# A change to a kernel

A Trainium2 kernel in raw Bass. Each change is traced through the code before it is run; then its result is given, and at the end why.

## The inputs

From the reference program:

~~~python
D_MODEL = 2048
BATCH = 1
SEQ = 256
DEPTH = 1
CHUNK = 64
Q_BLOCK = 128
ROPE_THETA = 10000.0
EPS = 1e-6
MIX_WIDTH = D_MODEL
HEAD_DIM = 128
A_WIDTH = MIX_WIDTH // 2
B_WIDTH = MIX_WIDTH - A_WIDTH
A_HEADS = A_WIDTH // HEAD_DIM
B_HEADS = B_WIDTH // HEAD_DIM
IDX_HEADS = 16
IDX_DIM = 64
TOPK_MAX = 256
SPLITS = (A_WIDTH, A_WIDTH, A_WIDTH, A_WIDTH, IDX_HEADS * IDX_DIM, IDX_DIM, IDX_HEADS,
          B_WIDTH, B_WIDTH, B_WIDTH, B_WIDTH)
N_IN = sum(SPLITS)
DEPTH_2 = 2
N_A = DEPTH_2 // 2
N_B = DEPTH_2 - N_A
POOL_WINDOWS = (2, 4, 8, 16)
N_POOL_GROUPS = len(POOL_WINDOWS)
POOL_GROUP = D_MODEL // N_POOL_GROUPS
N_DIFF_HEADS = D_MODEL // 256
DIFF_HEAD_DIM = D_MODEL // N_DIFF_HEADS // 2
V_HEAD_DIM = 2 * DIFF_HEAD_DIM
ROT_DIM = DIFF_HEAD_DIM // 4
ROPE_THETA_2 = 500000.0
D_FF = -(-8 * D_MODEL // (3 * 256)) * 256
_drawn_inputs = setup_inputs
def setup_inputs(seed=0):
    out = dict(first_inputs(seed))
    for name, value in second_inputs(seed + 1).items():
        if name != "x":
            out[name + "_2"] = value
    return out
def setup_inputs(seed=0):
    import zlib
    import numpy as np
    out = dict(_drawn_inputs(seed))
    spreads = {}
    factors = {'norm_g': 6.629,
     'q_norm_g': 8.0,
     'k_norm_g': 8.0,
     'idx_k_norm_g': 8.0,
     'hgrn_lb_logits': 8.0,
     'hgrn_norm_g': 27.035,
     'lambda_k1_2': 200.0,
     'lambda_k2_2': 200.0,
     'norm_mix_pre_2': 8.0,
     'norm_mix_post_2': 8.0,
     'norm_ffn_pre_2': 6.196,
     'norm_ffn_post_2': 8.0,
     'pool_scale_2': 6.328,
     'kv_norm_2': 8.0,
     'subln_gain_2': 38.973,
     'lambda_q1_2': 8.0}
    for name, (base, spread) in spreads.items():
        noise = np.random.default_rng([zlib.crc32(name.encode()), seed]).standard_normal(out[name].shape)
        drawn = base * np.exp(spread * noise) if base else spread * noise
        out[name] = jnp.asarray(drawn.astype(out[name].dtype))
    for name, factor in factors.items():
        out[name] = (out[name] * factor).astype(out[name].dtype)
    return out
~~~

## The kernel

This version passes the check below. Parts that the changes do not touch are left out, as marked.

~~~python
import numpy as np
import concourse.bass as bass
from concourse import mybir
F32 = mybir.dt.float32
F32R = mybir.dt.float32r
I32 = mybir.dt.int32
ALU = mybir.AluOpType
ACT = mybir.ActivationFunctionType
AX = mybir.AxisListType
P = 128
D = 2048
KT = D // P
T = 256
TT = T // P
HALF = 512
GW = 2 * HALF
SEG = 1024
IDX_D, IDX_H = 64, 16
SMALL = IDX_D + IDX_H
HEADS, HD = 8, 128
# ... lines 21 to 34 left out
RING = 5
HI_SLOTS = 4
SLAB = 2048
# ... lines 38 to 64 left out
class Stage:
    def __init__(self, name, groups, slabs, kt, halves, width, tiles, src, lhs, cols=SLAB, gain=None, k0=0):
        self.name, self.groups, self.slabs, self.kt = name, groups, slabs, kt
        self.halves, self.width, self.tiles = halves, width, tiles
        self.src = src
# ... lines 70 to 73 left out
    def bank(self, t, n):
        return TT * t + n
    def k(self, s, kk):
        return self.k0 + s * self.kt + kk
def build(nc, t_in, out):
    KB = 1024
    base = 8448
    def at(name, shape, kb, dtype=F32):
        return nc.alloc_sbuf_tensor_at(name, shape, dtype, offset=base + int(kb * KB))
    sem = nc.alloc_semaphore
# ... lines 84 to 96 left out
    proj = at("proj", [P, 9, TT, SEG], G0)
    I_Q, A_Q, A_K, A_V, A_G, R_F, R_Q, R_I, R_G = 0, 1, 2, 3, 4, 5, 6, 0, 8
    def slot(i):
        return G0 + 8 * i
    xn0 = at("xn0", [P, TT, D], slot(5))
# ... lines 102 to 110 stand in the diff
    gate_raw = [at(f"gate_raw{i}", [P, SLAB], kb) for i, kb in enumerate((G0 + 79, X1, X0, slot(8), slot(6)))]
    qiT = at("qiT", [P, IDX_H // 2, T], X0)
    relu = at("relu", [P, 2, 2, T], X1)
    sq_out = at("sq_out", [P, SEG], X1 + 4)
    turn_c = at("turn_c", [P, 2, TT, HD], slot(7) + 4)
    turn_s = at("turn_s", [P, 2, TT, HD], slot(7) + 6)
# ... lines 117 to 167 left out
    gcols = at("gcols", [P, 8, KT], S0 + 0.5)
# ... lines 169 to 177 left out
    ones = at("ones", [P, P], S0 + 6.5)
    rows2 = at("rows2", [2 * KT, P], S0 + 7)
    rstd, c_col, lb_col = stats[:, 12:14], at("c_col", [P, KT], S0 + 6.3125), at("lb_col", [P, 2 * HEADS], S0 + 6.375)
    gs, sh = at("gs", [P, KT], S0 + 6.4375), at("sh", [P, KT], S0 + 7.5)
# ... lines 182 to 188 left out
    N_MIX, N_POOL, N_FFN0, N_KV, N_Q, N_FFN1, B_SHIFT, B_SCALE = range(8)
    acc = nc.alloc_psum_tensor("acc", [P, 4, HALF], F32)
    wk = nc.alloc_psum_tensor("wk", [P, 4, HALF], F32)
    def wide(w, cols0, s0=0):
        def src(g, s, part):
# ... lines 194 to 198 left out
    ada_w, w_in = t_in["ada_w"][0], t_in["w_in"][0]
    R0 = 5 * SEG + SMALL
    FIRST = [4 * SEG, 0, SEG, 2 * SEG, 3 * SEG, R0 + SEG]
    FIRST_SEGS = (I_Q, A_Q, A_K, A_V, A_G, R_F)
# ... lines 203 to 221 left out
    S = Stage
    st_q1 = S("quarter1", 3, 2, 2, 2, HALF, 2, wide(w_in, FIRST), h)
    st_q2 = S("quarter2", 3, 2, 2, 2, HALF, 2, wide(w_in, FIRST, 2), h, k0=KT // 4)
    st_first = S("first", 3, 4, 2, 2, HALF, 2, wide(w_in, FIRST[3:]), h)
    st_second = S("second", 6, 4, 2, 2, HALF, 2, wide(w_in, FIRST, 4), h, k0=KT // 2)
# ... lines 227 to 236 left out
    slabs = [(st, g, s) for st in (st_q1, st_q2, st_first) for g in range(st.groups) for s in range(st.slabs)]
    slabs += [(st_second, 0, s) for s in range(4)] + [(st_small, 0, s) for s in range(2)]
    slabs += [(st_second, g, s) for g in range(1, 6) for s in range(4)]
    for st in (st_rest, st_out, st_pool, st_gu[0], st_down[0], st_k, st_q, st_v, st_o, st_gu[1], st_down[1]):
        slabs += [(st, g, s) for g in range(st.groups) for s in range(st.slabs)]
# ... lines 242 to 249 stand in the diff
    GATE_IN = (2, 1, 3, 1, 2, 3, 2, 3, 0, 4, 0, 4, 0, 3, 3, 0)
# ... lines 251 to 260 stand in the diff
        return m
    def gain_k(m, kk):
        st, g, s = slabs[m]
        return 4 * (2 * g + s) + kk if st is st_pool else 2 * s + kk
    def ada_slot(a):
        if a < 4:
            return raw[:, 1 + a]
        if a < N_QUARTER:
            return early_raw[a - 4]
        if a in (11, 12):
            return early_raw[a - 9]
        return ada_raw[ada_ring(a)] if a < N_MOD else gate_raw[GATE_IN[a - N_MOD]]
    def ada_wait(eng, a):
        if a < 4:
            eng.wait_ge(raw_landed[1 + a], 32)
        elif a < N_QUARTER:
            eng.wait_ge(early_landed[a - 4], 32)
        elif a in (11, 12):
            eng.wait_ge(early_landed[a - 9], 64)
        elif a < 11:
            eng.wait_ge(quarter_landed[a - 8], 32)
        elif a < N_MOD:
            eng.wait_ge(ada_landed[ada_ring(a)], 32 * (1 + (a - 13) // 3))
        else:
# ... lines 285 to 291 stand in the diff
        if s == 0 or st is st_pool:
            for t in range(st.tiles):
                for n in ([s] if st is st_pool else range(st.halves)):
                    b = st.bank(t, n)
                    use[st.name, g, b] = used[b]
                    used[b] += 1
                    ends = (t == 1) if st is st_pool else (t == st.tiles - 1 and n == st.halves - 1)
# ... lines 299 to 301 left out
    raw_landed = [sem(f"raw_landed{r}") for r in range(RING)]
    early_landed = [sem(f"early_landed{i}") for i in range(4)]
# ... lines 304 to 307 left out
    ada_added, ada_turned, mod_ready = sem("ada_added"), sem("ada_turned"), sem("mod_ready")
    hi_made = sem("hi_made")
    slab_split = sem("slab_split")
# ... lines 311 to 316 stand in the diff
    gate_b_in, pool_in, post0_in, diff_in, post1_in = (
        sem(n) for n in ("gate_b_in", "pool_in", "post0_in", "diff_in", "post1_in"))
    vec_step, pool_step = sem("vec_step"), sem("pool_step")
    i_turned, small_turned, ik_squares, ik_turned = (
        sem(n) for n in ("i_turned", "small_turned", "ik_squares", "ik_turned"))
    head_squares, head_turned, heads_scaled, k_scaled, small_out = (
        sem(n) for n in ("head_squares", "head_turned", "heads_scaled", "k_scaled", "small_out"))
# ... lines 324 to 328 left out
    x_half, x_back = sem("x_half"), sem("x_back")
    m_rstd_ready = sem("m_rstd_ready")
# ... lines 331 to 337 stand in the diff
    stored = sem("stored")
    lb_ready, lb_exp, lb_out, ag_silu = sem("lb_ready"), sem("lb_exp"), sem("lb_out"), sem("ag_silu")
# ... lines 340 to 344 left out
        sem(n) for n in ("r_turned", "r_act", "r_forget", "r_keep", "r_log"))
# ... lines 346 to 379 left out
    K_FILLS, Q_FILLS, SCORES, TURNS, NORMS = 10, 1, 3, 5, 13
    D_VALUES_AT = {11: (0, 1), 12: (2,), 13: (3,)}
    def fills_at(stage, n):
        first = (K_FILLS, Q_FILLS)[stage]
# ... lines 384 to 396 left out
    def free_at(st, g, t, n):
        b = st.bank(t, n)
        return acc_free[b], use[st.name, g, b] + 1
    def bank_wait(eng, st, g, t, n):
        b = st.bank(t, n)
        if (st.name, g, b) in done_no:
            eng.wait_ge(acc_done[b], done_no[st.name, g, b])
        elif st is st_pool:
# ... lines 405 to 419 stand in the diff
    def _(sp):
        def const(name, dst):
            a, w = CONSTS[name]
            sp.dma_start(dst, t_in["consts"][:, a:a + w]).then_inc(consts_in, 16)
        const("ident", ident[:])
        sp.dma_start(rows2[0:KT, :], t_in["c"][0].rearrange("(k p) -> k p", p=P)).then_inc(rows_in, 16)
        sp.dma_start(rows2[KT:2 * KT, :], t_in["hgrn_lb_logits"].rearrange("a (k p) -> (a k) p", p=P)).then_inc(rows_in, 16)
        def wait_summed(a):
            if a in PE_ADA:
                sp.wait_ge(ada_taken, PE_ADA.index(a) + 1)
            else:
                sp.wait_ge(ada_added, added(a + 1))
        def ada_fetch(a, landed):
            for part in range(2):
# ... lines 434 to 457 stand in the diff
                sp.wait_ge(slab_used, m - RING + 1)
            for part in range(2):
                src, (a, b), how = st.src(g, s, part)
                if how is None:
                    dst = raw[:, r, a:b]
                elif how == "part":
                    dst = raw[:, r, :].rearrange("p (k h n) -> p k h n", k=2, h=2)[:, :, part, :]
                else:
                    dst = raw[:, r, a:b].rearrange("p (k n) -> p k n", n=how)
                sp.dma_start(dst, src).then_inc(raw_landed[r], 16)
        for t in range(TT):
            for half in range(2):
                c = slice(half * GW, (half + 1) * GW)
                sp.wait_ge((x_half, x_ready)[half], 6 + t + 1)
                sp.dma_start(out[0, t * P:(t + 1) * P, c], x[:, t, c]).then_inc(stored, 16)
        sp.wait_ge(stored, 16 * 2 * TT)
    @block.tensor
    def _(pe):
        def product(st, g, s, tokens=range(TT), between=None):
# ... lines 477 to 479 left out
            if st.lhs is gt:
                pe.wait_ge(g_ready, 2 * FG * (st is st_down[1]) + s + 1)
            w_hi, w_lo = hi[:, m % HI_SLOTS], lo[:, place(m) % RING]
            if st is st_small:
                pe.wait_ge(h_ready, k_end)
                if s == 0:
                    pe.wait_ge(acc_free[0], use[st.name, g, 0])
                o = acc[0:SMALL, 0, 0:T]
                for kk in range(st.kt):
                    k, c = st.k(s, kk), slice(kk * SMALL, (kk + 1) * SMALL)
                    pe.matmul(o, w_hi[:, c], h_hi[:, :, k, :], start=k == 0, stop=False)
                    pe.matmul(o, w_lo[:, c], h_hi[:, :, k, :], start=False, stop=False)
                    mm = pe.matmul(o, w_hi[:, c], h_lo[:, :, k, :], start=False, stop=k == KT - 1)
                mm.then_inc(slab_used, 1)
                return
            for t in tokens:
                if st.lhs is not gt:
                    pe.wait_ge(h_ready, h_needed(st, k_end, t))
# ... lines 498 to 504 stand in the diff
                    for kk in range(st.kt):
                        if between and kk == 0 and n == 1 and st is not st_pool:
                            between()
                        if between and kk == 2:
                            between()
                        if st is st_pool:
                            k, first, last, a = (2 * g + s) * 4 + kk, kk == 0, kk == 3, kk * HALF
# ... lines 512 to 522 stand in the diff
                    elif last:
                        mm.then_inc(acc_done[b], 1)
        def run(st):
            for g in range(st.groups):
                for s in range(st.slabs):
# ... lines 528 to 542 left out
        def first_products(st, turn, banks_read=None, between=None):
# ... lines 544 to 568 left out
        def skewed_end(st, g, between, ahead=2):
            last = range(st.slabs - ahead, st.slabs)
# ... lines 571 to 574 left out
        def skewed_start(st, turn, turned=2):
# ... lines 576 to 588 left out
        pe.wait_ge(consts_in, 16)
        pe.wait_ge(rows_in, 16 * 2)
        pe.transpose(acc[:, 1, 0:2 * KT], rows2[:], ident[0:2 * KT, 0:2 * KT]).then_inc(rows_turned, 1)
# ... lines 592 to 599 stand in the diff
        def turn_xn(i):
            for kk in range(2):
                for t in range(TT):
# ... lines 603 to 643 stand in the diff
        fills.append([ik2[:, t, :] for t in range(TT)])
        for seg in (A_Q, A_K):
            for hp in range(4):
                fills.append([proj[:, seg, t, hh * HD:(hh + 1) * HD] for hh in (2 * hp, 2 * hp + 1) for t in range(TT)])
# ... lines 648 to 653 left out
        def i_scores(j):
            t, pair = j // 8, j % 8
# ... lines 656 to 701 left out
        def r_fill(i):
            seg, hp = (R_F if i < 4 else R_Q), i % 4
            bank = 2 + i % 2 if i < 4 else i % 4
# ... lines 705 to 726 left out
        def r_add(chunks, quad):
            last = 2 * chunks[-1] + quad
            if last < 4:
                pe.wait_ge(r_masked, last + 1)
            else:
                pe.wait_ge(r_state, last - 3)
# ... lines 733 to 740 left out
        def r_sum(i):
# ... lines 742 to 746 left out
            for c in range(4):
                hd = 4 * quad + c
                for half in range(2):
# ... lines 750 to 753 left out
                    ins = pe.matmul(wk[half * 64:half * 64 + 64, i, c * P:(c + 1) * P], r_qs[:, hd, tok:tok + 64],
                                    r_st[n - 1][:, hd, :], start=False, stop=True, skip_group_check=True)
            ins.then_inc(r_summed, 1)
        for m in range(N_FRONT):
            if m == 5:
                product(*slabs[m], (0,))
                second_columns()
                product(*slabs[m], (1,))
# ... lines 762 to 769 stand in the diff
                    ins = pe.transpose(wk[:, 0, t * P:t * P + SMALL], kiT[0:SMALL, t * P:(t + 1) * P],
                                       ident[0:SMALL, 0:SMALL])
# ... lines 772 to 830 left out
        def gate_rows(s):
            if number["out", 0, s] != T_GATE:
                return
            pe.wait_ge(ada_added, added(N_ADA))
# ... lines 835 to 846 left out
        def pool_turn(i):
# ... lines 848 to 851 left out
            for kk in range(4):
# ... lines 853 to 855 left out
                else:
                    pe.matmul(wk[:, i % 4, c:c + P], x_block(k, 1), bands[:, q, 1, P:T], start=kk == 0, stop=False,
                              skip_group_check=True)
# ... lines 859 to 915 left out
        def d_fill(i):
# ... lines 917 to 923 left out
            for c, (hd, t) in enumerate([(hd, t) for hd in (2 * hp, 2 * hp + 1) for t in range(TT)]):
                if i < 8:
                    src = kv[:, hd // 8, t, (hd % 8) * HD:(hd % 8 + 1) * HD]
                else:
                    src = q2[:, t, hd * HD:(hd + 1) * HD]
# ... lines 929 to 996 left out
    def _(act):
        made = [0]
        def conv(m):
            st = slabs[m][0]
            r = place(m) % RING
            act.wait_ge(raw_landed[r], 32 * (m // RING + (2 if r else 1)))
# ... lines 1003 to 1016 left out
        def run(st, evac, post=None):
# ... lines 1018 to 1024 left out
        def split(j, first, last):
            for i in range(first, last):
                t, q = FILLS_OF[j][i]
                act.wait_ge(turned, 8 * j + i + 1)
                dst = ho_hi if j == 5 and q < 2 else h_hi
                act.activation(dst[:, t, 4 * q:4 * q + 4, :], wk[:, i % 4, :].rearrange("p (k c) -> p k c", k=4), ACT.Copy
                               ).then_inc(h_hi_made, 1)
        def split_first(j, st):
            split(j, 0, 4)
            conv_to(number[st.name, 0, 2])
            split(j, 4, 6)
            conv_to(number[st.name, 0, 3])
# ... lines 1037 to 1043 stand in the diff
                src = xnT[:, :, k, :]
                act.activation(h_raw[:, k % 4].rearrange("p (t c) -> p t c", t=TT), src, ACT.Identity,
                               bias=sh[:, k:k + 1], scale=gs[:, k:k + 1])
                act.activation(h_hi[:, :, k, :], src, ACT.Identity,
                               bias=sh[:, k:k + 1], scale=gs[:, k:k + 1]).then_inc(h_hi_made, 1)
# ... lines 1049 to 1061 left out
        act.activation(c_col[:], c_col[:], ACT.Silu).then_inc(c_silu, 1)
# ... lines 1063 to 1067 left out
        for t in range(TT):
            act.activation(xn0[:, t], x[:, t], ACT.Copy, scale=rstd[:, t:t + 1]).then_inc(xn_ready, 1)
        def park(i):
            act.wait_ge(turned, i + 1)
            act.activation(xnT[:, :, 2 * i:2 * i + 2, :], wk[:, i % 4, :].rearrange("p (k t c) -> p t k c", k=2, t=TT), ACT.Copy
                           ).then_inc(xn_parked, 1)
# ... lines 1074 to 1082 left out
        def seg_evac(st, g, seg, func=ACT.Copy):
            for t in range(TT):
                for n in range(2):
# ... lines 1086 to 1091 stand in the diff
        turned_to = [(qiT, 2 * b2) for b2 in range(4)] + [(None, 0)] + [(qT, 2 * hp) for hp in range(4)] + \
                    [(kT, 2 * hp) for hp in range(4)]
        def a_fill_out(i):
            act.wait_ge(a_turned, i + 1)
            d, b = turned_to[i]
            dst = kiT[:] if d is None else d[:, b:b + 2, :].rearrange("p a t -> p (a t)")
            act.activation(dst, wk[:, 2 + i % 2, 0:dst.shape[1]], ACT.Copy).then_inc(a_out_act, 1)
# ... lines 1099 to 1112 left out
        def a_pts(j):
# ... lines 1114 to 1117 left out
            if t == 0:
                src = wk[:, 2, :].rearrange("p (e k q) -> p e k q", e=2, k=2)[:, :, 0, :]
                dst = probsT[:, hp].rearrange("p (e k) q -> p e k q", e=2)[:, :, 0, :]
            else:
                src = wk[:, 2, :]
                dst = probsT[:, hp].rearrange("p c q -> p (c q)")
            act.activation(dst, src, ACT.Copy).then_inc(a_pT, 1)
        def r_fill_out(i):
            hp = i % 4
            act.wait_ge(r_turned, i + 1)
            dst = (r_k if i < 4 else r_qs)[:, 2 * hp:2 * hp + 2, :].rearrange("p a t -> p (a t)")
            act.activation(dst, wk[:, 2 + i % 2 if i < 4 else i % 4, :], ACT.Sigmoid if i < 4 else ACT.Silu).then_inc(r_act, 1)
        def head_sums(seg, t):
            first = 16 * (seg == A_K) + 8 * t
            seg_wait(act, st_second, 1 + (seg == A_K))
            if first:
                act.wait_ge(head_squares, first)
            for hd in range(HEADS):
                act.activation(sq_out[:, hd * HD:(hd + 1) * HD], proj[:, seg, t, hd * HD:(hd + 1) * HD], ACT.Square,
                               accum_out=head_sq[:, first + hd:first + hd + 1]).then_inc(head_squares, 1)
        def k_scale(t):
            act.wait_ge(heads_scaled, 1)
            for hd in range(HEADS):
                v, c = proj[:, A_K, t, hd * HD:(hd + 1) * HD], 16 + 8 * t + hd
                act.activation(v, v, ACT.Copy, scale=head_rstd[:, c:c + 1]).then_inc(k_scaled, 1)
# ... lines 1143 to 1154 stand in the diff
                    seg_evac(st, g, REST_SEGS[g], ACT.Silu if g == 2 else ACT.Copy)
            if m < N_FRONT - 1:
                conv_to(m + 3)
# ... lines 1158 to 1168 left out
            if m == T_AG:
                seg_wait(act, st_second, 4)
                act.activation(proj[:, A_G], proj[:, A_G], ACT.Silu).then_inc(ag_silu, 1)
# ... lines 1172 to 1348 left out
        def k_evac(g, st=st_k, g0=0):
            for t in range(TT):
                b = st.bank(t, 0)
                bank_wait(act, st, g, t, 0)
                act.activation(kv[:, g0 + g, t, 0:HALF], acc[:, b, :], ACT.Copy, scale=rstd[:, t:t + 1]
                               ).then_inc(acc_free[b], 1)
        run(st_k, k_evac)
        def q_evac(g):
            for t in range(TT):
                bank_wait(act, st_q, g, t, 0)
                act.activation(q2[:, t, g * GW:g * GW + HALF], acc[:, st_q.bank(t, 0), :], ACT.Copy,
                               scale=rstd[:, t:t + 1]).then_inc(acc_free[st_q.bank(t, 0)], 1)
# ... lines 1361 to 1376 left out
        def d_fills_out(stage, n):
            for i in fills_at(stage, n):
                if i % 2 == 0:
                    act.wait_ge(d_turned, i + 1)
                    hp = i % 8
                    act.activation((k2T, q2T)[stage][:, 2 * hp:2 * hp + 2, :].rearrange("p a t -> p (a t)"),
                                   wk[:, i % 4, :], ACT.Copy).then_inc(d_out_act, 1)
# ... lines 1384 to 1418 left out
    def _(vec):
        steps = [0]
        made, ada_next = [0], [0]
        def step(ins):
            steps[0] += 1
            ins.then_inc(vec_step, 1)
            vec.wait_ge(vec_step, steps[0])
        def ada(a):
# ... lines 1427 to 1435 stand in the diff
                    vec.wait_ge(ada_added, added(a) + kk)
                    ins = vec.scalar_tensor_tensor(out=dst[:], in0=src, scalar=c_col[:, k:k + 1], in1=dst[:],
                                                   op0=ALU.mult, op1=ALU.add)
                ins.then_inc(ada_added, 1)
# ... lines 1440 to 1444 left out
        def conv(m):
# ... lines 1446 to 1449 left out
            for kk in range(n):
                c, k = slice(kk * w, (kk + 1) * w), gain_k(m, kk)
                vec.wait_ge(hi_made, 2 * m + 2 * kk // n + 1)
# ... lines 1453 to 1463 left out
        def run(st, evac, post=None):
# ... lines 1465 to 1492 left out
        def split_first(j, st, between=None):
# ... lines 1494 to 1500 left out
        def split_modulated(i):
            vec.wait_ge(h_hi_made, 2 * i + 2)
# ... lines 1503 to 1519 stand in the diff
            rsqrt(rstd[:], stats[:, 0:2], D, stats[:, 4:6], stats[:, 6:8])
            vec.sem_inc(rstd_ready, 1)
        vec.wait_ge(rows_turned, 1)
        vec.tensor_copy(c_col[:], acc[:, 1, 0:KT]).then_inc(cols_out, 1)
        step(vec.tensor_copy(lb_col[:], acc[:, 1, KT:2 * KT]))
# ... lines 1525 to 1531 stand in the diff
        vec.wait_ge(x0_squares, TT)
# ... lines 1533 to 1544 stand in the diff
        conv_to(2)
        def tables():
            vec.wait_ge(xn_ready, TT)
# ... lines 1548 to 1567 left out
            vec.tensor_scalar(A[1], A[3], -1.0, float(np.pi / 2), ALU.mult, ALU.add).then_inc(angles_ready, 1)
# ... lines 1569 to 1575 left out
        def lower():
# ... lines 1577 to 1580 left out
            vec.tensor_scalar(omlb, lb, -1.0, 1.0, ALU.mult, ALU.add).then_inc(lb_out, 1)
# ... lines 1582 to 1587 left out
        def i_sum(j):
            t, pair = j // 8, j % 8
# ... lines 1590 to 1672 left out
        def rope_index(v, a, b, heads, t, last):
# ... lines 1674 to 1681 left out
            vec.tensor_tensor(v[:, :, 1, :], a[:, :, 1, :], b[:, :, 0, :], ALU.add).then_inc(last, 1)
# ... lines 1683 to 1694 left out
        def rope_heads(seg, t):
# ... lines 1696 to 1702 left out
            vec.tensor_tensor(v, a, b, ALU.add).then_inc(head_turned, 1)
            vec.wait_ge(head_turned, 2 * i + t + 1)
        def head_scales():
            rsqrt(head_rstd[:], head_sq[:], HD, head_t1[:], head_t2[:])
# ... lines 1707 to 1713 stand in the diff
                        o = proj[:, FIRST_SEGS[g], t, n * HALF:(n + 1) * HALF]
                        bank_wait(vec, st, g, t, n)
                        vec.tensor_tensor(o, acc[:, b, :], o, ALU.add).then_inc(acc_free[b], 1)
# ... lines 1717 to 1722 left out
            if m in T_IROPE:
# ... lines 1724 to 1726 left out
                else:
                    seg_wait(vec, st_second, 0)
# ... lines 1729 to 1740 left out
                head_scales()
            if m == T_LB:
                bounds()
# ... lines 1744 to 1752 stand in the diff
                split_modulated(i + 1)
            if m == T_IFILL:
# ... lines 1755 to 1964 left out
        def k_evac(g, st=st_k, g0=0):
# ... lines 1966 to 2021 left out
        def lam_gains():
            vec.wait_ge(diff_in, 16 * 7)
            step(vec.tensor_tensor(lam4[:, 0:2, :], lam4[:, 0:2, :], lam4[:, 2:4, :], ALU.mult))
            vec.tensor_reduce(lam_s, lam4[:, 0:2, :], AX.X, ALU.add).then_inc(lam_sums, 1)
# ... lines 2026 to 2056 left out
        for t in range(TT):
# ... lines 2058 to 2060 left out
            vec.wait_ge(acc_free[2 * t + 1], use["down1", 1, 2 * t + 1] + 1)
# ... lines 2062 to 2064 left out
    def _(pool):
        steps = [0]
        def step(ins):
            steps[0] += 1
            ins.then_inc(pool_step, 1)
            pool.wait_ge(pool_step, steps[0])
        def early_rows():
            for name, dst in (("inv_freq", inv_freq), ("chunk_causal", chunk_causal), ("chunk_start", chunk_start)):
                a, w = CONSTS[name]
                pool.dma_start(dst[:], t_in["consts"][:, a:a + w]).then_inc(phase_in, 16)
            pool.dma_start(pos_i[:], t_in["positions"].rearrange("b (t p) -> p (b t)", p=P),
                           allow_slow_non_contiguous=True).then_inc(pos_in, 16)
            for name, dst in (("q_norm_g", qn_g), ("k_norm_g", kn_g), ("idx_k_norm_g", ik_g), ("hgrn_norm_g", rn_g)):
                pool.dma_start(dst[:], t_in[name][0:1, :].to_broadcast([P, dst.shape[1]])).then_inc(bc_in, 16)
        for a in range(13, N_MOD):
            pool.wait_ge(ada_added, added(a - 4 if a < N_START else a - 2))
            for part in range(2):
                src, dst = ada_part(a, part)
                pool.dma_start(dst, src).then_inc(ada_landed[ada_ring(a)], 16)
# ... lines 2084 to 2090 stand in the diff
            pool.wait_ge(sem, value)
            for part in range(2):
                src, dst = ada_part(N_MOD + i, part)
                pool.dma_start(dst, src).then_inc(gate_landed[GATE_IN[i]], 16)
        for i, before in enumerate((N_MOD - 3, N_MOD - 2, N_MOD - 1, N_MOD + 1, N_MOD, N_MOD + 2, N_MOD + 4, N_MOD + 5)):
            gate_slab(i, ada_added, added(before + 1))
# ... lines 2097 to 2099 left out
        pool.dma_start(gate[0:1, GW:D], t_in["ada_b"][0:1, 2 * D + GW:3 * D]).then_inc(gate_b_in, 16)
# ... lines 2101 to 2114 left out
        pool.dma_start(pscale[:], t_in["pool_scale_2"][0:1, :].to_broadcast([P, D])).then_inc(pool_in, 16)
        pool.dma_start(gain_g[:], t_in["norm_mix_post_2"][0:1, :].to_broadcast([P, D])).then_inc(pool_in, 16)
# ... lines 2117 to 2123 left out
        pool.dma_start(gain_a[:], t_in["norm_ffn_post_2"][0:1, :].to_broadcast([P, D])).then_inc(post0_in, 16)
        pool.wait_ge(x_ready, 4)
        for name, dst in (("causal", causal[:]), ("rope2", rope2[:].rearrange("p t f -> p (t f)"))):
            a, w = CONSTS[name]
            pool.dma_start(dst, t_in["consts"][:, a:a + w]).then_inc(diff_in, 16)
# ... lines 2129 to 2132 left out
        for buf, rotated, st in ((kv, k2_rotated, st_k), (q2, q2_rotated, st_q)):
            for g in range(2):
                seg_wait(pool, st, g)
                for t in range(TT):
                    part = kv[:, g, t, :] if buf is kv else q2[:, t, g * GW:(g + 1) * GW]
# ... lines 2138 to 2149 left out
        pool.dma_start(gain_g[:], t_in["norm_mix_post_2"][1:2, :].to_broadcast([P, D])).then_inc(mix1_in, 16)
        pool.wait_ge(slab_used, number["gu1", FG - 1, 7] + 1)
        pool.dma_start(gain_a[:], t_in["norm_ffn_post_2"][1:2, :].to_broadcast([P, D])).then_inc(post1_in, 16)
# ... lines 2153 to 2171 left out
~~~

## The check

Each version is built for the chip and then run in the instruction-level simulator with its race detector on. The run must end, and the outputs must be finite and agree with the reference within bounds. A version can fail by a data race, a semaphore race, a deadlock, NaN or inf, wrong values, a read of memory that it has not written, or a refusal by the build. The simulator fills memory that was never written with NaN and refuses most reads of bytes that still belong to an earlier tile.

## Change 1, to the kernel above

~~~diff
--- before.py
+++ after.py
@@ -102,9 +102,7 @@
     tmp1 = at("tmp1", [P, SEG], G0 + 79)
     tmp2 = at("tmp2", [P, SEG], G0 + 83)
     gate = at("gate", [P, D], slot(7))
-    quarter_sum = at("quarter_sum", [P, 4, HALF], slot(7))
-    ada_sum = [quarter_sum[:, 0], quarter_sum[:, 1], quarter_sum[:, 2], quarter_sum[:, 3], tmp1, tmp2,
-               gate[:, 0:GW], gate[:, GW:D]]
+    ada_sum = [gate[:, 0:GW], gate[:, GW:D], tmp1, tmp2, gate[:, 0:GW], gate[:, GW:D]]
     ang = at("ang", [P, 4, TT * 96], X1)
     ada_raw = [at("ada_raw0", [P, SLAB], slot(8)), at("ada_raw1", [P, SLAB], X0), at("ada_raw2", [P, SLAB], X1)]
     early_raw = [at(f"early_raw{i}", [P, SLAB], slot(1 + i)) for i in range(4)]
@@ -242,8 +240,7 @@
     number = {(st.name, g, s): m for m, (st, g, s) in enumerate(slabs)}
     N_SLABS = len(slabs)
     N_FRONT = number["out", 0, 0]
-    ADA_COLS = (0, D, HALF, D + HALF, GW, D + GW, 2 * D, 2 * D + GW)
-    ADA_END = (4, 8, 12, 16, 24, 32, 40, 48)
+    ADA_COLS = (0, HALF, GW, D + GW, 2 * D, 2 * D + GW)
     N_ADA, N_MOD, N_QUARTER, N_START = 48, 32, 8, 16
     PE_ADA = (1, 3)
     GATE_AT = (24, 25, 26, 27, 28, 30, 32, 33, 47, 49, 52, 54, 55, 66, 68, 72)
@@ -251,10 +248,6 @@
     def ada_until(m):
         gates = sum(t <= m for t in GATE_AT)
         return N_MOD + gates if gates else (7, 8, 9, 11, 13, 14, 16)[m] if m < 7 else min(N_START + m - 7, N_MOD)
-    def ada_block(a):
-        return a // 4 if a < N_START else 4 + (a - N_START) // 8
-    def ada_rows(a):
-        return range(4 * (a % 4), 4 * (a % 4) + 4) if a < N_START else range(2 * (a % 8), 2 * (a % 8) + 2)
     def ada_ring(a):
         return (a - 8) % 3 if a < 11 else (a - 13) % 3
     def place(m):
@@ -285,7 +278,7 @@
             i = a - N_MOD
             eng.wait_ge(gate_landed[GATE_IN[i]], 32 * (GATE_IN[:i].count(GATE_IN[i]) + 1))
     def added(a):
-        return sum(len(ada_rows(i)) for i in range(a) if i not in PE_ADA)
+        return 2 * (a - sum(p < a for p in PE_ADA))
     use, done_no = {}, {}
     used, signalled = [0] * 4, [0] * 4
     for st, g, s in slabs:
@@ -311,6 +304,7 @@
     slab_used = sem("slab_used")
     acc_done = [sem(f"acc_done{b}") for b in range(4)]
     acc_free = [sem(f"acc_free{b}") for b in range(4)]
+    acc_loaded = [sem(f"acc_loaded{b}") for b in range(4)]
     consts_in, rows_in, gains_in, x_in, pos_in, bc_in, phase_in = (
         sem(n) for n in ("consts_in", "rows_in", "gains_in", "x_in", "pos_in", "bc_in", "phase_in"))
     m_gained = sem("m_gained")
@@ -331,7 +325,7 @@
     x_piece = sem("x_piece")
     bands_ready, pool_rstd = sem("bands_ready"), sem("pool_rstd")
     rstd_ready = sem("rstd_ready")
-    xn_parked = sem("xn_parked")
+    xn_parked, gains_out = sem("xn_parked"), sem("gains_out")
     turned, h_hi_made, h_ready = sem("turned"), sem("h_hi_made"), sem("h_ready")
     g_turned, g_hi_made, g_ready = sem("g_turned"), sem("g_hi_made"), sem("g_ready")
     m_squares = sem("m_squares")
@@ -405,15 +399,18 @@
             eng.wait_ge(slab_used, number[st.name, g, n] + 1)
         else:
             eng.wait_ge(slab_used, number[st.name, g, st.slabs - 1] + 1)
+    LOADED = [("quarter2", 1), ("quarter2", 2), ("second", 2), ("second", 3)]
     def seg_wait(eng, st, g):
         for t in range(st.tiles):
             for n in range(st.halves):
                 eng.wait_ge(*free_at(st, g, t, n))
     def ada_part(a, part):
-        n = len(ada_rows(a)) // 2
-        k, c = ada_rows(a)[n * part], ADA_COLS[ada_block(a)]
-        src = ada_w[k * P:(k + n) * P, c:c + GW // n].rearrange("(k p) n -> p k n", p=P)
-        return src, ada_slot(a)[:, part * GW:(part + 1) * GW].rearrange("p (k n) -> p k n", k=n)
+        k, c = 2 * (a % 8) + part, ADA_COLS[a // 8]
+        dst = ada_slot(a)[:, part * GW:(part + 1) * GW]
+        if a >= N_START:
+            return ada_w[k * P:(k + 1) * P, c:c + GW], dst
+        both = ada_w[k * P:(k + 1) * P, 0:2 * D].rearrange("p (e n) -> p e n", e=2)
+        return both[:, :, c:c + HALF], dst.rearrange("p (e n) -> p e n", e=2)
     block = nc.Block()
     block.__enter__()
     @block.sync
@@ -434,24 +431,38 @@
                 src, dst = ada_part(a, part)
                 sp.dma_start(dst, src).then_inc(landed, 16)
         for a in range(4):
+            if a >= 2:
+                ada_wait(sp, a - 2)
             ada_fetch(a, raw_landed[1 + a])
         for a in range(4, N_QUARTER - 1):
+            ada_wait(sp, a - 2)
             ada_fetch(a, early_landed[a - 4])
+        ada_wait(sp, 5)
         for m in range(N_SLABS):
             st, g, s = slabs[m]
             r = place(m) % RING
             if m == 1:
+                ada_wait(sp, 6)
                 ada_fetch(N_QUARTER - 1, early_landed[3])
+                sp.wait_ge(raw_landed[0], 32)
             if m == 2:
+                ada_wait(sp, N_QUARTER - 1)
                 ada_fetch(8, quarter_landed[0])
+                sp.wait_ge(raw_landed[1], 64)
             if m == 3:
+                ada_wait(sp, 8)
                 for a in (9, 10):
                     sp.wait_ge(xn_ready, a - 8)
                     ada_fetch(a, quarter_landed[a - 8])
+                    sp.wait_ge(raw_landed[2], 64)
+                ada_wait(sp, 9)
             if m == 4:
+                ada_wait(sp, 10)
                 for a in (11, 12):
                     sp.wait_ge(ada_added, added(a - 4))
                     ada_fetch(a, early_landed[a - 9])
+                    sp.wait_ge(raw_landed[3], 64)
+                ada_wait(sp, 11)
             if 1 <= m < RING:
                 wait_summed(m - 1)
             elif m:
@@ -498,7 +509,9 @@
                 for n in ([s] if st is st_pool else range(st.halves)):
                     b = st.bank(t, n)
                     if m == 0:
-                        pe.wait_ge(mod_ready, (1, 2, 2, 2)[b])
+                        pe.wait_ge(mod_ready, (1, 1, 2, 2)[b])
+                    elif s == 0 and (st.name, g) in LOADED:
+                        pe.wait_ge(acc_loaded[b], LOADED.index((st.name, g)) + 1)
                     elif s == 0 or st is st_pool:
                         pe.wait_ge(acc_free[b], use[st.name, g, b])
                     o = acc[:, b, 0:st.width]
@@ -512,11 +525,13 @@
                         else:
                             k, a = st.k(s, kk), (kk * st.halves + n) * st.width
                             first, last = s == 0 and kk == 0, s == st.slabs - 1 and kk == st.kt - 1
+                            first = first and (st.name, g) not in LOADED
                         c = slice(a, a + st.width)
                         l_hi, l_lo = st.lhs(k, t)
-                        pe.matmul(o, l_hi, w_hi[:, c], start=first, stop=False)
-                        pe.matmul(o, l_hi, w_lo[:, c], start=False, stop=False)
-                        mm = pe.matmul(o, l_lo, w_hi[:, c], start=False, stop=last)
+                        loaded = (st.name, g) in LOADED
+                        pe.matmul(o, l_hi, w_hi[:, c], start=first, stop=False, skip_group_check=loaded)
+                        pe.matmul(o, l_hi, w_lo[:, c], start=False, stop=False, skip_group_check=loaded)
+                        mm = pe.matmul(o, l_lo, w_hi[:, c], start=False, stop=last, skip_group_check=loaded)
                     ends_slab = (t == st.tiles - 1) and (st is st_pool or n == st.halves - 1)
                     if ends_slab:
                         mm.then_inc(slab_used, 1)
@@ -592,8 +607,8 @@
         pe.wait_ge(gains_in, 16 * 7)
         pe.transpose(acc[:, 0, 0:P], rows[:], ident[:]).then_inc(rows_turned, 1)
         def ada_columns(block, cols):
-            pe.wait_ge(ada_added, added(ADA_END[block]))
-            for k in range(4 if block < 4 else 8):
+            pe.wait_ge(ada_added, added(8 * (block + 1)))
+            for k in range(GW // P):
                 ins = pe.matmul(cols[:, k:k + 1], ada_sum[block][:, k * P:(k + 1) * P], ones[:, 0:1],
                                 start=True, stop=True)
             ins.then_inc(ada_turned, 1)
@@ -603,41 +618,37 @@
                     b = (kk * TT + t) * P
                     ins = pe.transpose(wk[:, i % 4, b:b + P], xn0_block(2 * i + kk, t), ident[:])
             return ins
-        def ada_direct(a, f):
-            for kk, k in enumerate(ada_rows(a)):
-                b = kk * HALF + f * P
-                ins = pe.matmul(shift_col(f), ada_slot(a)[:, b:b + P], c_col[:, k:k + 1],
-                                start=a == PE_ADA[0] and f == 0 and kk == 0, stop=False, skip_group_check=True)
-            return ins
-        def shift_col(f):
-            return acc[:, 3, f:f + 1]
-        def scale_col(f):
-            return acc[:, 2 - f // 2, f % 2:f % 2 + 1]
+        def quarter_col(banks, e, f):
+            b = 2 * (f // 2) + e
+            return banks[:, b, f % 2:f % 2 + 1]
+        def quarter_columns(block, banks, start):
+            pe.wait_ge(ada_added, added(8 * (block + 1)))
+            for pair in range(2):
+                for e in range(2):
+                    for f in (2 * pair, 2 * pair + 1):
+                        ins = pe.matmul(quarter_col(banks, e, f), ada_sum[block][:, e * HALF + f * P:e * HALF + (f + 1) * P],
+                                        ones[:, 0:1], start=start, stop=True, skip_group_check=not start)
+                ins.then_inc(ada_turned, 1)
         pe.wait_ge(c_silu, 1)
+        pe.wait_ge(gains_out, 1)
         for a in PE_ADA:
             ada_wait(pe, a)
-            for f in range(4):
-                ins = ada_direct(a, f)
+            for e in range(2):
+                for f in range(4):
+                    for part in range(2):
+                        b = part * GW + e * HALF + f * P
+                        ins = pe.matmul(quarter_col(acc, e, f), ada_slot(a)[:, b:b + P], c_col[:, 2 * a + part:2 * a + part + 1],
+                                        start=a == PE_ADA[0] and f % 2 == 0 and part == 0, stop=False, skip_group_check=True)
             ins.then_inc(ada_taken, 1)
-        pe.wait_ge(ada_added, added(4))
-        for f in range(4):
-            ins = pe.matmul(shift_col(f), ada_sum[0][:, f * P:(f + 1) * P], ones[:, 0:1], start=False, stop=True,
-                            skip_group_check=True)
-        ins.then_inc(ada_turned, 1)
         pe.wait_ge(xn_ready, TT)
         for i in range(8):
             if i >= 4:
                 pe.wait_ge(xn_parked, i - 3)
             turn_xn(i).then_inc(turned, 1)
-        pe.wait_ge(ada_added, added(N_QUARTER))
-        for f in range(4):
-            ins = pe.matmul(scale_col(f), ada_sum[1][:, f * P:(f + 1) * P], ones[:, 0:1], start=True, stop=True)
-            if f % 2:
-                ins.then_inc(ada_turned, 1)
+        quarter_columns(0, acc, False)
         def second_columns():
             pe.wait_ge(xn_parked, 8)
-            ada_columns(2, wk[:, 0, 0:4])
-            ada_columns(3, wk[:, 1, 0:4])
+            quarter_columns(1, wk, True)
         fills = []
         for b2 in range(4):
             fills.append([proj[:, I_Q, t, (2 * b2 + bb) * P:(2 * b2 + bb + 1) * P] for bb in range(2) for t in range(TT)])
@@ -762,8 +773,8 @@
             else:
                 product(*slabs[m])
             if m == T_COLS:
-                ada_columns(4, wk[:, 2, 0:8])
-                ada_columns(5, wk[:, 3, 0:8])
+                ada_columns(2, wk[:, 2, 0:8])
+                ada_columns(3, wk[:, 3, 0:8])
             if m == T_IK - 1:
                 seg_wait(pe, st_small, 0)
                 for t in range(TT):
@@ -1037,7 +1048,7 @@
             split(j, 6, 8)
         def split_modulated(i):
             act.wait_ge(xn_parked, i + 1)
-            act.wait_ge(mod_ready, (1, 2, 3, 3, 4, 4, 4, 4)[i])
+            act.wait_ge(mod_ready, (1, 2, 3, 4, 5, 5, 5, 5)[i])
             if i >= 2:
                 act.wait_ge(h_ready, 2 * (i - 1))
             for k in (2 * i, 2 * i + 1):
@@ -1086,6 +1097,13 @@
                     bank_wait(act, st, g, t, n)
                     act.activation(proj[:, seg, t, n * HALF:(n + 1) * HALF], acc[:, st.bank(t, n), :], func
                                    ).then_inc(acc_free[st.bank(t, n)], 1)
+        def seg_load(st, g, seg):
+            for t in range(TT):
+                for n in range(2):
+                    b = st.bank(t, n)
+                    act.wait_ge(acc_free[b], use[st.name, g, b])
+                    act.activation(acc[:, b, :], proj[:, seg, t, n * HALF:(n + 1) * HALF], ACT.Copy
+                                   ).then_inc(acc_loaded[b], 1)
         def small_evac():
             bank_wait(act, st_small, 0, 0, 0)
             act.activation(kiT[0:SMALL, :], acc[0:SMALL, 0, 0:T], ACT.Copy).then_inc(acc_free[0], 1)
@@ -1143,12 +1161,14 @@
         for m in range(N_FRONT):
             st, g, s = slabs[m]
             if s == st.slabs - 1:
-                if st is st_q1:
+                if st is st_q1 or (st.name, g) in LOADED:
                     seg_evac(st, g, FIRST_SEGS[g])
                 if st is st_first:
                     seg_evac(st, g, FIRST_SEGS[3 + g])
                 if st is st_small:
                     small_evac()
+                if (st.name, g + 1) in LOADED:
+                    seg_load(st, g + 1, FIRST_SEGS[g + 1])
                 if st is st_rest:
                     if g >= 1:
                         act.wait_ge(a_scored, 8)
@@ -1427,9 +1447,9 @@
             ada_wait(vec, a)
             if a in (N_MOD, N_MOD + 8):
                 vec.wait_ge(gate_b_in, 16 * (a // 8 - 3))
-            w = SLAB // len(ada_rows(a))
-            for kk, k in enumerate(ada_rows(a)):
-                src, dst = ada_slot(a)[:, kk * w:(kk + 1) * w], ada_sum[ada_block(a)]
+            for kk in range(2):
+                k = 2 * (a % 8) + kk
+                src, dst = ada_slot(a)[:, kk * GW:(kk + 1) * GW], ada_sum[a // 8]
                 if k == 0 and a < N_MOD:
                     ins = vec.tensor_scalar(dst[:], src, c_col[:, k:k + 1], None, ALU.mult)
                 else:
@@ -1503,17 +1523,21 @@
             k = slice(2 * i, 2 * i + 2)
             vec.tensor_tensor(h_lo[:, :, k, :], h_raw[:, 2 * i % 4:2 * i % 4 + 2].rearrange("p k (t c) -> p t k c", t=TT),
                               h_hi[:, :, k, :], ALU.subtract).then_inc(h_ready, 2)
-        def modulation(c, shift_cols, scale_cols, signal):
+        def modulation():
+            c, shift_cols, scale_cols, signal = slice(8, 16), wk[:, 2, 0:8], wk[:, 3, 0:8], 5
             vec.wait_ge(ada_turned, signal)
             step(vec.tensor_tensor(sh[:, c], shift_cols, gcols[:, B_SHIFT, c], ALU.add))
             vec.wait_ge(ada_turned, signal + 1)
             step(vec.tensor_tensor(gs[:, c], scale_cols, gcols[:, B_SCALE, c], ALU.add))
             vec.tensor_tensor(gs[:, c], gs[:, c], gcols[:, N_MIX, c], ALU.mult).then_inc(mod_ready, 1)
-        def first_scales(signal, first, last):
-            vec.wait_ge(ada_turned, signal)
-            for k in range(first, last):
-                ins = vec.tensor_scalar(gs[:, k:k + 1], acc[:, 2 - k // 2, k % 2:k % 2 + 1],
-                                        gcols[:, B_SCALE, k:k + 1], gcols[:, N_MIX, k:k + 1], ALU.add, ALU.mult)
+        def quarter_scales(q, pair, banks):
+            vec.wait_ge(ada_turned, 2 * q + pair + 1)
+            c = slice(4 * q + 2 * pair, 4 * q + 2 * pair + 2)
+            vec.tensor_tensor(sh[:, c], banks[:, 2 * pair, 0:2], gcols[:, B_SHIFT, c], ALU.add)
+            for f in range(2):
+                k = 4 * q + 2 * pair + f
+                ins = vec.tensor_scalar(gs[:, k:k + 1], banks[:, 2 * pair + 1, f:f + 1], gcols[:, B_SCALE, k:k + 1],
+                                        gcols[:, N_MIX, k:k + 1], ALU.add, ALU.mult)
             ins.then_inc(mod_ready, 1)
         def row_scale(j):
             vec.wait_ge(x_squares, 2 * j + 4)
@@ -1525,7 +1549,8 @@
         vec.wait_ge(c_silu, 1)
         ada_to(1)
         vec.wait_ge(rows_turned, 2)
-        step(vec.tensor_copy(gcols[:].rearrange("p a k -> p (a k)"), acc[:, 0, 0:P]))
+        vec.tensor_copy(gcols[:].rearrange("p a k -> p (a k)"), acc[:, 0, 0:P]).then_inc(gains_out, 1)
+        vec.wait_ge(gains_out, 1)
         step(vec.memset(ones[:], 1.0))
         step(vec.tensor_scalar(gcols[:, B_SCALE, :], gcols[:, B_SCALE, :], 1.0, None, ALU.add))
         ada_to(4)
@@ -1533,12 +1558,10 @@
         rsqrt(rstd[:], stats[:, 0:2], D, stats[:, 4:6], stats[:, 6:8])
         vec.sem_inc(rstd0_ready, 1)
         ada_to(N_QUARTER - 1)
-        vec.wait_ge(ada_turned, 1)
-        step(vec.tensor_tensor(sh[:, 0:4], acc[:, 3, 0:4], gcols[:, B_SHIFT, 0:4], ALU.add))
         conv_to(0)
         ada_to(N_QUARTER)
-        first_scales(2, 0, 2)
-        first_scales(3, 2, 4)
+        quarter_scales(0, 0, acc)
+        quarter_scales(0, 1, acc)
         split_modulated(0)
         conv_to(1)
         split_modulated(1)
@@ -1707,7 +1730,7 @@
             vec.tensor_scalar(head_rstd[:, 0:16], head_rstd[:, 0:16], HD ** -0.5, None, ALU.mult).then_inc(heads_scaled, 1)
         for m in range(N_FRONT):
             st, g, s = slabs[m]
-            if (st is st_second or st is st_q2) and s == st.slabs - 1:
+            if (st is st_second or st is st_q2) and s == st.slabs - 1 and (st.name, g) not in LOADED:
                 for t in range(TT):
                     for n in range(2):
                         b = st.bank(t, n)
@@ -1744,9 +1767,10 @@
             if m == T_LB + 3:
                 lower()
             if m == 4:
-                modulation(slice(4, 8), wk[:, 0, 0:4], wk[:, 1, 0:4], 4)
+                quarter_scales(1, 0, wk)
+                quarter_scales(1, 1, wk)
             if m == T_COLS:
-                modulation(slice(8, 16), wk[:, 2, 0:8], wk[:, 3, 0:8], 6)
+                modulation()
             if m in (4, T_COLS, T_COLS + 1):
                 i = 2 if m == 4 else 4 + 2 * (m - T_COLS)
                 split_modulated(i)
@@ -2084,7 +2108,7 @@
             if a == 18:
                 early_rows()
             if a == 22:
-                pool.wait_ge(ada_turned, 5)
+                pool.wait_ge(ada_turned, 4)
                 step(pool.memset(gate[:, 0:GW], 0.0))
                 pool.dma_start(gate[0:1, 0:GW], t_in["ada_b"][0:1, 2 * D:2 * D + GW]).then_inc(gate_b_in, 16)
         def gate_slab(i, sem, value):
~~~

### Trace

1. The hunks, in order.
   - Buffers: `quarter_sum` goes. `ada_sum` becomes six 1024-wide buffers: `gate` low, `gate` high, `tmp1`, `tmp2`, `gate` low, `gate` high.
   - Constants: `ADA_COLS` has six entries, `ADA_END`, `ada_block` and `ada_rows` go, and `added` counts two per slab.
   - Semaphores: `acc_loaded[0..3]` and `gains_out` are new.
   - `LOADED` is new, and `ada_part` fetches shift and scale columns together for a < 16.
   - sync: landing waits pace the fetches.
   - `product`: `LOADED` groups wait `acc_loaded`, never set `start`, and skip the group check.
   - tensor: `quarter_col` and `quarter_columns` use four banks of `acc`, later of `wk`.
   - scalar: new `mod_ready` thresholds, `seg_load`, and `seg_evac` for `LOADED`.
   - vector: two products per slab, `quarter_scales`, `gains_out`, and no evacuation of `LOADED`.
   - gpsimd: the memset waits `ada_turned` 4.

2. Coverage of the sums. `a // 8` gives a=0–7 block 0, 8–15 block 1, 16–23 block 2, and 40–47 block 5. Block 0 takes columns 0–511 and 2048–2559, and block 1 takes 512–1023 and 2560–3071. Block 2 takes shift 1024–2047, and block 3 takes scale from 3072. With `k = 2 * (a % 8) + part`, a=7 gives rows 14 and 15. The destination is `[P, 2, 512]` inside 1024 columns and matches its source. All 16 row blocks and all columns are covered.

3. Counts of `ada_added`. `ins.then_inc(ada_added, 1)` fires twice per slab outside `PE_ADA`. After a=7, six slabs give 12, and `added(8)` = 2·(8−2) = 12. After a=15, `added(16)` = 28, and at the end 92. Inside a slab `added(a) + kk` waits for the previous product, and k=0 with a < 32 overwrites without reading. For a=32 the product accumulates onto the memset gate, and `16 * (a // 8 - 3)` is 16, then 32 for a=40.

4. Does `gate` get overwritten while live? Block 1 uses `gate[:, GW:D]`, over which `turn_c` and `turn_s` lie. The old quarter sums of blocks 2 and 3 lay there too and lived until the fifth `ada_turned`. The new increments are 1, 2 from `quarter_columns(0)`, 3, 4 from `quarter_columns(1)`, then 5 and 6. `pool.wait_ge(ada_turned, 4)` therefore follows every read of blocks 0 and 1. The calls of `tables` are left out. A table write before a=8 would already have been destroyed in the passing code, since a=8–15 wrote both halves of that region. The vector queue waits 4 in `quarter_scales(1, 1)`, so a later write there is ordered.

5. Does a `start` erase a partial column? For a=1, start is set at f=0 and f=2, part 0, once in each of banks 0–3 (`2 * (f // 2) + e`). Column 1 then finds its bit clear and overwrites; part 1 and a=3 add. The Trainium skill's PSUM page states exactly that behaviour. `quarter_columns(0, acc, False)` adds the vector sum. On `wk`, `start=True` in column 1 clears bits but leaves column 0's finished data.

6. Are those banks free? Bank 0 held the gains transposition, and `pe.wait_ge(gains_out, 1)` follows its copy. Bank 1's two copies lie earlier on vector: c_col is consumed before `c_silu`, and lb_col carries a `step`. On `wk`, `xn_parked` 8 frees all four banks. `ones` is written before the a=4 sum that `added(8)` covers.

7. Is there a bank conflict around `quarter_scales`? `ada_turned` 1 covers banks 0 and 1, which vector reads while the tensor engine may write 2 and 3. Slab 0 waits `(1, 1, 2, 2)[b]`, so `mod_ready` 1 frees banks 0 and 1, and 2 frees the others. Later `wk` banks 2 and 3 are rewritten at T_COLS after `added(24)`; vector reaches a=23 only after its m=4 work. Closed.

8. Is `mod_ready` right? It rises to 1, 2 in quarter 0, to 3, 4 in quarter 1, and to 5 in `modulation`. Scalar uses `(1, 2, 3, 4, 5, ...)[i]`, where i covers k=2i and 2i+1. The `sh` write carries no increment, but the last gs write follows it on the same in-order queue and carries the signal; vector itself does not read `sh` back.

9. Do the new waits on sync close a cycle? For a=2 it waits raw_landed[1] ≥ 32 (a=0), and for a=6 early_landed[0] ≥ 32 (a=4). At m=1 slab 0 gives raw_landed[0]=32; at m=2 slab 1 lifts raw_landed[1] from 32 to 64. At m=3 raw_landed[2] ≥ 64 is slab 2, and at m=4 raw_landed[3] ≥ 64 is slab 3. a=11 then waits early_landed[2] ≥ 64, from a=6 and a=11. Each new wait names transfers already issued on this queue, and each threshold is the complete total so far. No cycle and no partial count.

10. Does `LOADED` lose or double a partial sum? For bank b the uses are q1 g0–g2 = 0, 1, 2, then q2 g0 = 3, q2 g1 = 4. At m=7 scalar runs `seg_load` for q2 g1, waiting `acc_free[b]` ≥ 4: vector has drained q2 g0, and the earlier A_Q evacuation (increment 2 on the same bank) has finished. It writes A_Q into the bank, and `acc_loaded[b]` becomes 1. At m=8 the tensor engine waits 1. At m=9 scalar drains q2 g1, then loads A_K for q2 g2 under count 2. `second` g2 is 3, and g3 with A_V is 4. Vector's condition excludes these groups, so `acc_free` still gains one per use.

11. The risky point: the skill's PSUM page warns that only a zero seed is safe whatever the bits. Are the bits known here? The group before each load is q2 g0, q2 g1, second g1 and second g2. q2 g0 and second g1 wrote all 512 columns and 128 partitions after a `start`, so every bit is set. The loaded groups clear nothing, and ScalarE writes leave bits alone. `small` opens bank 0 with a start, but second g1 follows it over the full width. No printed line puts another matmul in `acc` between. The first product therefore adds to the seed. The write is fp32, legal for ScalarE into PSUM.

12. Can scalar block for ever in `seg_load`? At m=7 it waits vector's q2 g0 evacuation, which needs slab 7. Scalar's printed `conv_to(m + 3)` made slabs through 9 by iteration 6, so slab 7 does not depend on the blocked queue. Vector's own conversion lead and the T_ schedule in `second` are partly left out; nothing printed makes vector wait for scalar work behind the load.

13. Do readers of A_K and A_V still have an order? `head_sums` uses `seg_wait(act, st_second, 2)`, based on `acc_free`, which scalar now raises after its own evacuation. `k_scale` rewrites A_K on scalar after `heads_scaled`. The waits in `rope_heads` are left out. The other printed `seg_wait` calls guard other segments, and their counts are unchanged.

14. Weighing. No fault was followed to a failure. The riskiest access is the accumulation onto ScalarE-written PSUM, closed by the full-width `start` group just before each chain of loaded groups and by `pe.wait_ge(acc_loaded[b], ...)`. What remains open is the unprinted schedule around `seg_load` and the reads of A_K. The forecast is a pass.

Verdict before the run: it passes the check (chance of passing: 80 in 100).

### Result

The version passed the check.

## Why change 1 passed

A near version failed with a semaphore race:

~~~text
SemaphoreRace: SP (I-188) waits for semaphore $108 early_landed3 >= 16, which can be met by SP (I-184) (incremented it to 16) and also by SP (I-185) (incremented it to 32): on hardware the wait may pass after either.
~~~

From that version to this one:

~~~diff
--- before.py
+++ after.py
@@ -326,5 +326,5 @@
     bands_ready, pool_rstd = sem("bands_ready"), sem("pool_rstd")
     rstd_ready = sem("rstd_ready")
-    xn_parked = sem("xn_parked")
+    xn_parked, gains_out = sem("xn_parked"), sem("gains_out")
     turned, h_hi_made, h_ready = sem("turned"), sem("h_hi_made"), sem("h_ready")
     g_turned, g_hi_made, g_ready = sem("g_turned"), sem("g_hi_made"), sem("g_ready")
@@ -400,5 +400,5 @@
         else:
             eng.wait_ge(slab_used, number[st.name, g, st.slabs - 1] + 1)
-    LOADED = [("quarter2", 1), ("quarter2", 2), ("second", 1), ("second", 2), ("second", 3)]
+    LOADED = [("quarter2", 1), ("quarter2", 2), ("second", 2), ("second", 3)]
     def seg_wait(eng, st, g):
         for t in range(st.tiles):
@@ -446,5 +446,4 @@
                 ada_fetch(N_QUARTER - 1, early_landed[3])
                 sp.wait_ge(raw_landed[0], 32)
-                sp.wait_ge(early_landed[3], 16)
             if m == 2:
                 ada_wait(sp, N_QUARTER - 1)
@@ -632,5 +631,5 @@
                 ins.then_inc(ada_turned, 1)
         pe.wait_ge(c_silu, 1)
-        pe.wait_ge(ada_added, added(3))
+        pe.wait_ge(gains_out, 1)
         for a in PE_ADA:
             ada_wait(pe, a)
@@ -1169,6 +1168,5 @@
                 if st is st_small:
                     small_evac()
-                    seg_load(st_second, 1, FIRST_SEGS[1])
-                if st in (st_q2, st_second) and g and (st.name, g + 1) in LOADED or st is st_q2 and g == 0:
+                if (st.name, g + 1) in LOADED:
                     seg_load(st, g + 1, FIRST_SEGS[g + 1])
                 if st is st_rest:
@@ -1552,5 +1550,6 @@
         ada_to(1)
         vec.wait_ge(rows_turned, 2)
-        step(vec.tensor_copy(gcols[:].rearrange("p a k -> p (a k)"), acc[:, 0, 0:P]))
+        vec.tensor_copy(gcols[:].rearrange("p a k -> p (a k)"), acc[:, 0, 0:P]).then_inc(gains_out, 1)
+        vec.wait_ge(gains_out, 1)
         step(vec.memset(ones[:], 1.0))
         step(vec.tensor_scalar(gcols[:, B_SCALE, :], gcols[:, B_SCALE, :], 1.0, None, ALU.add))
~~~

The new pacing on `sp` could most easily have broken. `ada_fetch` sends each slab as two transfers, and each does `.then_inc(landed, 16)`, so a wait for 16, the value after one half, has two candidate increments once both halves are issued.

The near version held such a wait after `ada_fetch(N_QUARTER - 1, early_landed[3])`: `sp.wait_ge(early_landed[3], 16)`. Its message names the wait I-188 and the increments I-184 (to 16) and I-185 (to 32), the two halves of a=7. The rule comes from the message: a wait that either of two increments can meet is a race when the later one is ordered neither after the wait nor after the earlier one. The DMA page agrees: two transfers in flight on one semaphore fill each other's count, so an intermediate value does not say which bytes landed.

This version drops that line and keeps the wait that both versions have at m=2, `ada_wait(sp, N_QUARTER - 1)`, which is `eng.wait_ge(early_landed[a - 4], 32)`: both halves, the whole total issued by then. The other new landing waits are whole totals too: 32 for a first slab, 64 for `raw_landed[1]` to `raw_landed[3]` after slabs 1 to 3, and 64 for `early_landed[2]` after a=6 and a=11.

The non-zero seed that `seg_load` writes into PSUM holds because each chain of loaded groups follows a full-width group with `start`, leaving every bit set.

The trace in hindsight. The forecast was right.

Step 9 decided it: "each threshold is the complete total so far" recounts correctly and is the property the near version broke. Step 11 closed the seed: quarter2 g0 and second g1 open with `start` over 512 columns, so the loaded groups accumulate.

Steps 4, 12 and 13 leaned partly on left-out lines: the calls of `tables`, the body of `conv_to`, and the waits in `rope_heads`. The pass settles those doubts for the simulator only; on a chip they are not run.

To carry over. When landing waits are added to pace transfers that go out in two halves on one semaphore, check that each threshold equals everything issued on it so far, not the value after one half, unless the increments left out are ordered after those it counts.
